# A change to a kernel

A Trainium2 kernel in Tile for eight cores. Each change is traced through the code before it is run; then its result is given, and at the end why.

## The inputs

From the reference program:

~~~python
D_MODEL = 1024
BATCH = 1
SEQ = 2048
DEPTH = 1
D_MIX = D_MODEL
D_A = D_MIX // 4
D_B = D_MIX // 4
D_C = D_MIX // 2
A_HEADS = 4
A_HEAD_DIM = D_A // A_HEADS
SGU_CHUNK = 128
CONV_WIDTH = 31
C_HEADS = 4
C_HEAD_DIM = D_C // C_HEADS
HGRN_CHUNK = 64
LN_EPS = 1e-5
DEEPNORM_ALPHA = (2 * DEPTH) ** 0.25
DEEPNORM_BETA = (8 * DEPTH) ** -0.25
SPLIT_SIZES = (D_A, D_A, D_A, D_B, D_B, D_B, D_C, D_C, D_C, D_C)
D_IN = 3 * D_A + 3 * D_B + 4 * D_C
kernel_name = "hybrid_sgu_conformer_hgrn2_deepnorm"
_first_inputs = setup_float32
_narrow_inputs = setup_float32
~~~

The reference program's inputs, by name, type and shape, before any split over the cores:

~~~text
x: bfloat16 [1, 2048, 1024]
w_in: bfloat16 [1, 1024, 3584]
sgu_ln_g: bfloat16 [1, 256]
sgu_ln_b: bfloat16 [1, 256]
sgu_w: bfloat16 [1, 4, 128, 128]
sgu_b: bfloat16 [1, 4, 128]
conv_w: bfloat16 [1, 31, 256]
conv_b: bfloat16 [1, 256]
conv_ln_g: bfloat16 [1, 256]
conv_ln_b: bfloat16 [1, 256]
hgrn_lb: bfloat16 [1, 512]
hgrn_norm_g: bfloat16 [1, 512]
w_out: bfloat16 [1, 1024, 1024]
post_ln_g: bfloat16 [1, 1024]
post_ln_b: bfloat16 [1, 1024]
~~~

## The kernel

This version passes the check below.

~~~python
import ml_dtypes
import numpy as np
import concourse.bass as bass
import concourse.tile as tile
from concourse import mybir
from concourse.libnrt import PhysicalAddress, get_dma_mask_from_physical
from concourse.replica_groups import logical_to_physical_core_id
F32 = mybir.dt.float32
BF = mybir.dt.bfloat16
U8 = mybir.dt.uint8
AF = mybir.ActivationFunctionType
ALU = mybir.AluOpType
ET = mybir.EngineType
ALPHA = 2.0 ** 0.25
EPS = 1e-5
GROUPS = [list(range(8))]
LEVELS = [1, 2, 4, 8, 16]
SEND_GROUPS = [[1], [4, 5], [2, 3, 6, 7]]
def input_shard_spec():
    return {}
def _consts():
    eye = np.eye(128, dtype=np.float32)
    m32 = np.zeros((128, 32), np.float32)
    m32[np.arange(128), np.arange(128) % 32] = 1.0
    f = np.concatenate([eye, np.triu(np.ones((128, 128), np.float32)), m32], axis=1).astype(ml_dtypes.bfloat16)
    m = np.zeros((128, len(LEVELS), 64), np.uint8)
    for li, h in enumerate(LEVELS):
        ts = [t for t in range(128) if (t // h) % 2 == 1]
        for j, t in enumerate(ts):
            lo = (t // (2 * h)) * 2 * h
            m[lo:lo + h, li, j] = 1
    mb = m.reshape(128, -1).view(ml_dtypes.bfloat16)
    return np.ascontiguousarray(np.concatenate([f, mb], axis=1))
def _route_to_rank0(arm, rank):
    base = arm.logical - arm.logical % 8
    dst = logical_to_physical_core_id(base, arm.node_id_4)
    src = logical_to_physical_core_id(base + rank, arm.node_id_4)
    return dst, get_dma_mask_from_physical(src, dst)
def kernel(tc, ins, outs):
    nc = tc.nc
    out = outs[0]
    x, w_in, w_out = ins["x"], ins["w_in"], ins["w_out"]
    v, s, g, te = nc.vector, nc.scalar, nc.gpsimd, nc.tensor
    NCST = 288 + len(LEVELS) * 32
    const_d = nc.inline_tensor(_consts(), name="const_c")
    with (
        tc.tile_pool(name="cst", bufs=1) as cst,
        tc.tile_pool(name="wts", bufs=1) as wts,
        tc.tile_pool(name="act", bufs=1) as act,
        tc.tile_pool(name="lvl", bufs=2) as lvl,
        tc.tile_pool(name="mp", bufs=3) as mp,
        tc.tile_pool(name="dr", bufs=1, space=bass.MemoryType.DRAM) as dr,
        tc.tile_pool(name="pj", bufs=2, space=bass.MemoryType.PSUM) as pj,
        tc.tile_pool(name="ps", bufs=2, space=bass.MemoryType.PSUM) as ps,
        tc.tile_pool(name="pz", bufs=1, space=bass.MemoryType.PSUM) as pz,
    ):
        kon = cst.tile([128, NCST], BF, name="kon")
        nc.scalar.dma_start(out=kon[:, 0:128], in_=const_d[:, 0:128])
        ident, caus, m32 = kon[:, 0:128], kon[:, 128:256], kon[:, 256:288]
        maskt = kon[:, 288:NCST].bitcast(U8).rearrange("p (l j) -> p l j", j=64)
        wg = {}
        win = w_in.rearrange("o (k p) e -> p (o k) e", p=128)
        wg["cf"] = wts.tile([128, 8, 512], BF, name="w_cf")
        nc.scalar.dma_start(out=wg["cf"][:, 0:4, 0:256], in_=win[:, 0:4, 2048:2304])
        s.preload_act_table_set("sigmoid_and_others")
        ones = cst.tile([128, 256], BF, name="ones")
        v.memset(ones[:], 1.0)
        xn = act.tile([128, 2, 1024], BF, name="xn")
        xh = act.tile([32, 1024], BF, name="xh")
        v.memset(xh[:].bitcast(F32), 0.0)
        cwr = cst.tile([64, 128], BF, name="cwr")
        v.memset(cwr[:].bitcast(F32), 0.0)
        vec = cst.tile([10, 128], BF, name="vec")
        for gi in range(8):
            na = 4 if gi < 7 else 3
            if gi % 2 == 0:
                eng = g
            else:
                eng = nc.scalar
            eng.dma_start(out=cwr[8 * gi:8 * gi + 8, 0:32 * na].rearrange("b (a c) -> b a c", c=32),
                          in_=ins["conv_w"][0, 4 * gi:4 * gi + na, :].rearrange("a (b c) -> b a c", c=32))
        g.dma_start(out=vec[0:2, :], in_=ins["conv_b"].rearrange("o (c p) -> (o c) p", p=128))
        g.dma_start(out=vec[2:4, :], in_=ins["conv_ln_g"].rearrange("o (c p) -> (o c) p", p=128))
        g.dma_start(out=vec[4:6, :], in_=ins["conv_ln_b"].rearrange("o (c p) -> (o c) p", p=128))
        g.dma_start(out=vec[6:10, :], in_=ins["hgrn_norm_g"].rearrange("o (c p) -> (o c) p", p=128))
        pid = nc.sync.partition_id()
        xrows = x.rearrange("b s d -> (b s) d")
        nc.sync.dma_start(out=xn[:, 0, :], in_=xrows[bass.ds(pid * 256, 128), :])
        nc.sync.dma_start(out=xn[:, 1, :], in_=xrows[bass.ds(pid * 256 + 128, 128), :])
        hoff = nc.sync.snap((pid + 7) % 8)
        def load_w(name, lo, n=512, parts=1, eng=nc.sync):
            t = wts.tile([128, 8, n], BF, name="w_" + name)
            m = n // parts
            for i in range(parts):
                eng.dma_start(out=t[:, :, i * m:(i + 1) * m], in_=win[:, :, lo + i * m:lo + (i + 1) * m])
            wg[name] = t
        one_n = cst.tile([128, 128], BF, name="one_n")
        v.memset(one_n[:], 1.0 / 128)
        one_c = cst.tile([128, 128], BF, name="one_c")
        v.memset(one_c[:], 1.0 / 256)
        epsc = cst.tile([128, 1], F32, name="epsc")
        v.memset(epsc[:], EPS)
        mhalf = cst.tile([128, 4], F32, name="mhalf")
        v.memset(mhalf[:], -0.5)
        sfx = act.tile([128, 4, 258], F32, name="sfx")
        v.memset(sfx[:, :, 256:258], 1.0)
        hb = act.tile([128, 2, 292], BF, name="hb")
        v.memset(hb[:, :, 288:292].bitcast(F32), 0.0)
        pre_s = act.tile([128, 8, 64], BF, name="pre_s")
        v.memset(pre_s[:, 0, :].bitcast(F32), 0.0)
        suf = act.tile([128, 4, 256], F32, name="suf")
        g.memset(suf[:], 1.0)
        xT = act.tile([128, 8, 288], BF, name="xT")
        fT = act.tile([128, 4, 256], F32, name="fT")
        pre = act.tile([128, 4, 256], BF, name="pre")
        kT = act.tile([128, 4, 256], BF, name="kT")
        qT = act.tile([128, 4, 256], BF, name="qT")
        kk = act.tile([128, 4, 256], BF, name="kk")
        qq = act.tile([128, 4, 256], BF, name="qq")
        V = act.tile([128, 2, 512], BF, name="V")
        P = act.tile([128, 8, 128], BF, name="P")
        P01 = act.tile([128, 4, 128], BF, name="P01")
        msg = act.tile([128, 8, 66], BF, name="msg")
        got = act.tile([128, 8, 66], BF, name="got")
        run = act.tile([128, 7, 64], F32, name="run")
        Sb = act.tile([128, 8, 64], BF, name="Sb")
        sg = act.tile([128, 2, 288], BF, name="sg")
        yT = act.tile([128, 8, 256], BF, name="yT")
        agT = act.tile([128, 2, 256], BF, name="agT")
        bgT = act.tile([128, 2, 256], BF, name="bgT")
        cgT = act.tile([128, 4, 256], BF, name="cgT")
        hs = act.tile([128, 8, 286], BF, name="hs")
        vg = act.tile([128, 2, 256], BF, name="vg")
        vn = act.tile([128, 2, 256], BF, name="vn")
        uT = act.tile([128, 2, 256], BF, name="uT")
        wT = cst.tile([128, 4, 128], BF, name="wT")
        vT = cst.tile([128, 10], F32, name="vT")
        vga = cst.tile([128, 4], F32, name="vga")
        cb = act.tile([128, 2, 256], BF, name="cb")
        cen = act.tile([128, 2, 256], BF, name="cen")
        every = [wts.tile([128, 8, 1024], BF, name=f"every{t}") for t in range(2)]
        own = pid == 0
        orow = out.rearrange("b (r t p) d -> p (b r) t d", r=8, t=2)
        hdr = dr.tile([256, 292], BF, name="hdr")
        def projT(name, b0, nb, off=32, n=256, pool=None, tag="pj"):
            p = (pool or pj).tile([128, nb, n], F32, tag=tag, name="p_" + name)
            for b in range(nb):
                for k in range(8):
                    te.matmul(p[:, b, :], lhsT=wg[name][:, k, (b0 + b) * 128:(b0 + b + 1) * 128],
                              rhs=xT[:, k, off:off + n], start=(k == 0), stop=(k == 7))
            return p
        def projN(name, t, lo, n):
            p = pj.tile([128, n], F32, tag="pj", name="pn_" + name)
            for k in range(8):
                te.matmul(p[:], lhsT=xT[:, k, 32 + t * 128:160 + t * 128], rhs=wg[name][:, k, lo:lo + n],
                          start=(k == 0), stop=(k == 7))
            return p
        with tc.collective(replica_groups=GROUPS, shared_outs=[got[:], Sb[:]] + [e[:, 1:8, :] for e in every], sems=14) as cc:
            with tc.manual_schedule():
                own_s = nc.scalar.snap(nc.scalar.partition_id()) == 0
                warm = pj.tile([128, 256], F32, tag="pj", name="p_warm")
                for _ in range(14):
                    te.matmul(warm[:], lhsT=ones[:, 0:128], rhs=ones[:], start=True, stop=True)
                nc.sync.dma_start(out=wg["cf"][:, 4:8, 0:256], in_=win[:, 4:8, 2048:2304])
                nc.sync.dma_start(out=wg["cf"][:, :, 256:512], in_=win[:, :, 2304:2560])
                nc.sync.dma_start(out=xh[:, :], in_=xrows[bass.ds(hoff * 256 + 224, 32), :], cond=(pid > 0))
                nc.sync.dma_start(out=kon[:, 128:NCST], in_=const_d[:, 128:NCST])
                load_w("cq", 1536, parts=2)
                load_w("bv", 768, parts=2)
                load_w("ci", 2560)
                load_w("auv", 0)
                load_w("ag", 512, 256)
                for t in range(2):
                    for half in range(2):
                        p = (pj if t == 0 else ps).tile([128, 4, 128], BF, tag="ps" if t else "pj", name="p_xt")
                        for k in range(4):
                            kx = half * 4 + k
                            te.transpose(p[:, k, :], xn[:, t, kx * 128:(kx + 1) * 128], ident)
                        v.tensor_copy(out=xT[:, half * 4:half * 4 + 4, 32 + t * 128:160 + t * 128], in_=p[:])
                T = {1: fT}
                def f_proj(hp):
                    if hp:
                        return projT("cf", hp * 2, 2)
                    p = pj.tile([128, 2, 256], F32, tag="pj", name="p_cf0")
                    for t in range(2):
                        for b in range(2):
                            for k in range(8):
                                te.matmul(p[:, b, t * 128:(t + 1) * 128], lhsT=wg["cf"][:, k, b * 128:(b + 1) * 128],
                                          rhs=xT[:, k, 32 + t * 128:160 + t * 128], start=(k == 0), stop=(k == 7))
                    return p
                def f_half(hp, p):
                    h2 = slice(hp * 2, hp * 2 + 2)
                    s.activation(out=fT[:, h2, :], in_=p[:], func=AF.Sigmoid)
                    s.activation(out=kT[:, h2, :], in_=p[:], func=AF.Sigmoid, scale=-1.0)
                    s.activation(out=pre[:, h2, :], in_=p[:], func=AF.Sigmoid)
                    for hd in range(hp * 2, hp * 2 + 2):
                        v.tensor_tensor_scan(out=sfx[:, hd, 0:256][:, ::-1], data0=fT[:, hd, ::-1], data1=ones[:],
                                             initial=1.0, op0=ALU.mult, op1=ALU.mult)
                    v.tensor_tensor(out=kk[:, h2, :], in0=kT[:, h2, :], in1=sfx[:, h2, 1:257], op=ALU.mult)
                p = f_proj(0)
                f_half(0, p)
                p1 = f_proj(1)
                pw = ps.tile([128, 64], BF, tag="ps", name="p_cw")
                te.transpose(pw[:], cwr[:], ident[0:64, 0:64])
                cwT = cst.tile([128, 64], BF, name="cwT")
                v.tensor_scalar(out=cwT[:], in0=pw[:], scalar1=0.5, scalar2=None, op0=ALU.mult)
                wst = cst.tile([128, 64, 32], BF, name="wst")
                g.tensor_tensor(out=wst[:], in0=m32.unsqueeze(1).broadcast_to([128, 64, 32]),
                                in1=cwT[:].unsqueeze(2).broadcast_to([128, 64, 32]), op=ALU.mult)
                f_half(1, p1)
                s.preload_act_table_set("silu_and_others")
                p = ps.tile([128, 8, 32], BF, tag="ps", name="p_xt")
                for k in range(8):
                    te.transpose(p[:, k, :], xh[:, k * 128:(k + 1) * 128], ident[0:32, 0:32])
                v.tensor_copy(out=xT[:, :, 0:32], in_=p[:])
                for l in range(1, 8):
                    tl = act.tile([128, 4, 256 >> l], F32 if l == 7 else BF, name=f"T{l}")
                    pv_ = T[1 << (l - 1)][:].rearrange("p h (b two) -> p h b two", two=2)
                    v.tensor_tensor(out=tl[:], in0=pv_[:, :, :, 0], in1=pv_[:, :, :, 1], op=ALU.mult)
                    T[1 << l] = tl
                for u in range(2):
                    v.tensor_copy(out=msg[:, u::2, 64:66].bitcast(F32), in_=sfx[:, :, 0:1])
                for hp in range(2):
                    p = projT("cq", hp * 2, 2)
                    s.activation(out=qT[:, hp * 2:hp * 2 + 2, :], in_=p[:], func=AF.Silu)
                Ms, pend = {}, {}
                def views(h):
                    return lambda ap: ap[:].rearrange("p n (b two h) -> p n b two h", two=2, h=h)
                def up(h):
                    bv, nb = views(h), 128 // h
                    M = mp.tile([128, 4, 256], BF, name="M")
                    Ms[h] = M
                    Mv, prev, sufv, qv, kv = bv(M), bv(pre), bv(suf), bv(qT), bv(kT)
                    if h == 1:
                        g.tensor_copy(out=Mv[:, :, :, 0, :], in_=kv[:, :, :, 0, :])
                        g.tensor_copy(out=sufv[:, :, :, 0, :], in_=prev[:, :, :, 1, :])
                    else:
                        g.tensor_tensor(out=Mv[:, :, :, 0, :], in0=kv[:, :, :, 0, :], in1=sufv[:, :, :, 0, :], op=ALU.mult)
                    v.tensor_tensor(out=Mv[:, :, :, 1, :], in0=qv[:, :, :, 1, :], in1=prev[:, :, :, 1, :], op=ALU.mult)
                    if h < 128:
                        Tv = T[h][:].rearrange("p n (b two) -> p n b two", two=2)
                        if h > 1:
                            g.tensor_tensor(out=sufv[:, :, :, 0, :], in0=sufv[:, :, :, 0, :],
                                            in1=Tv[:, :, :, 1].unsqueeze(3).broadcast_to([128, 4, nb, h]), op=ALU.mult)
                        v.tensor_tensor(out=prev[:, :, :, 1, :], in0=prev[:, :, :, 1, :],
                                        in1=Tv[:, :, :, 0].unsqueeze(3).broadcast_to([128, 4, nb, h]), op=ALU.mult)
                    else:
                        v.tensor_tensor(out=qq[:, :, 0:128], in0=qT[:, :, 0:128], in1=pre[:, :, 0:128], op=ALU.mult)
                def gram(h):
                    M = Ms[h]
                    if h < 32:
                        pm = ps.tile([128, 8, 64], F32, tag="ps", name="p_m")
                        for t in range(2):
                            for hd in range(4):
                                r = M[:, hd, t * 128:(t + 1) * 128].rearrange("p (b two h) -> p b two h", two=2, h=h)[:, :, 1, :]
                                te.matmul(pm[:, t * 4 + hd, :], lhsT=M[:, hd, t * 128:(t + 1) * 128], rhs=r, start=True, stop=True)
                    elif h < 128:
                        pm = ps.tile([128, 8, 64], F32, tag="ps", name="p_m")
                        for b in range(64 // h):
                            lo = 2 * h * b
                            for t in range(2):
                                for hd in range(4):
                                    te.matmul(pm[lo:lo + h, t * 4 + hd, 0:h], lhsT=M[:, hd, t * 128 + lo:t * 128 + lo + h],
                                              rhs=M[:, hd, t * 128 + lo + h:t * 128 + lo + 2 * h], start=True, stop=True, tile_position=(0, lo))
                    else:
                        pm = ps.tile([128, 4, 128], F32, tag="ps", name="p_m2")
                        for hd in range(4):
                            te.matmul(pm[:, hd, :], lhsT=M[:, hd, 0:128], rhs=M[:, hd, 128:256], start=True, stop=True)
                    pend[h] = pm
                def merge(h):
                    pm = pend[h]
                    if h < 32:
                        Pv = P[:].rearrange("p n (b two h) -> p n b two h", two=2, h=h)[:, :, :, 1, :]
                        mk = maskt[:, LEVELS.index(h), :].rearrange("p (b h) -> p b h", h=h).unsqueeze(1).broadcast_to([128, 8, 64 // h, h])
                        v.copy_predicated(out=Pv, mask=mk, data=pm[:].rearrange("p n (b h) -> p n b h", h=h))
                    elif h < 128:
                        for b in range(64 // h):
                            lo = 2 * h * b
                            s.copy(out=P[lo:lo + h, :, lo + h:lo + 2 * h], in_=pm[lo:lo + h, :, 0:h])
                    else:
                        s.copy(out=P01[:], in_=pm[:])
                        for hd in range(4):
                            s.activation(out=qq[:, hd, 128:256], in_=Ms[128][:, hd, 128:256], func=AF.Copy, scale=T[128][:, hd, 0:1])
                def diag(t):
                    pd = ps.tile([128, 4, 128], F32, tag="ps", name="p_d")
                    for h in range(4):
                        te.matmul(pd[:, h, :], lhsT=kT[:, h, t * 128:(t + 1) * 128], rhs=qT[:, h, t * 128:(t + 1) * 128], start=True, stop=True)
                    v.tensor_tensor(out=P[:, t * 4:t * 4 + 4, :], in0=pd[:], in1=ident.unsqueeze(1).broadcast_to([128, 4, 128]), op=ALU.mult)
                sgp = []
                def glu(c):
                    p = projT("bv", 2 + c, 1, off=0, n=288)
                    s.activation(out=sg[:, c, :], in_=p[:, 0, :], func=AF.Tanh, scale=0.5)
                def val(c):
                    sgp.append(projT("bv", c, 1, off=0, n=288, pool=pz, tag=f"z0{c}"))
                def hmul(c):
                    v.scalar_tensor_tensor(out=hb[:, c, 0:288], in0=sg[:, c, :], scalar=1.0, in1=sgp[c][:, 0, :], op0=ALU.add, op1=ALU.mult)
                def ci(t):
                    p = projN("ci", t, 0, 512)
                    s.copy(out=V[:, t, :], in_=p[:])
                def vgate(t):
                    p = projN("auv", t, 256, 256)
                    s.activation(out=vg[:, t, :], in_=p[:], func=AF.Gelu_apprx_tanh)
                glu(0)
                up(1)
                diag(0)
                diag(1)
                glu(1)
                gram(1)
                up(2)
                merge(1)
                val(0)
                gram(2)
                up(4)
                merge(2)
                val(1)
                hmul(0)
                gram(4)
                up(8)
                hmul(1)
                merge(4)
                load_w("bg", 1280, 256)
                load_w("cg", 3072)
                nc.sync.dma_start(out=hdr[:].rearrange("(c p) t -> p c t", p=128), in_=hb[:])
                sw = cst.tile([128, 4, 128], BF, name="sw")
                nc.sync.dma_start(out=sw[:], in_=ins["sgu_w"].rearrange("o h t s -> t (o h) s"))
                lng = cst.tile([128, 256], BF, name="lng")
                lnb = cst.tile([128, 256], BF, name="lnb")
                nc.sync.dma_start(out=lng[:], in_=ins["sgu_ln_g"].broadcast_to([128, 256]))
                nc.sync.dma_start(out=lnb[:], in_=ins["sgu_ln_b"].broadcast_to([128, 256]))
                for a in range(4):
                    nc.sync.dma_start(out=hs[32 * a:32 * a + 32, :, :], in_=hdr[:].rearrange("(b c) t -> c b t", c=32)[:, :, a:a + 286])
                bsb = cst.tile([128, 2, 128], BF, name="bsb")
                for h in range(4):
                    nc.sync.dma_start(out=bsb[64 * (h % 2):64 * (h % 2) + 64, h // 2, :],
                                      in_=ins["sgu_b"][0, h:h + 1, :].broadcast_to([64, 128]))
                ci(0)
                pk = pz.tile([128, 8, 128], BF, tag="z10", name="p_k")
                for hd in range(4):
                    for t in range(2):
                        te.transpose(pk[:, hd * 2 + t, :], kk[:, hd, t * 128:(t + 1) * 128], ident)
                kn = act.tile([128, 8, 128], BF, name="kn")
                s.copy(out=kn[:, 0:4, :], in_=pk[:, 0:4, :])
                s.copy(out=kn[:, 4:8, :], in_=pk[:, 4:8, :])
                gram(8)
                up(16)
                merge(8)
                ci(1)
                s.preload_act_table_set("gelu_apprx_tanh_and_others")
                gram(16)
                up(32)
                merge(16)
                vgate(0)
                pS = pz.tile([128, 4, 128], F32, tag="z11", name="p_S")
                for hd in range(4):
                    for t in range(2):
                        te.matmul(pS[:, hd, :], lhsT=kn[:, hd * 2 + t, :], rhs=V[:, t, hd * 128:(hd + 1) * 128], start=(t == 0), stop=(t == 1))
                s.copy(out=msg[:, :, 0:64], in_=pS[:].rearrange("p h (u v) -> p (h u) v", u=2))
                gram(32)
                merge(32)
                up(64)
                inc = cc.remote_dma_broadcast_einops(got[:], msg[:], remote_sem=cc.sems[0], rearrange="R P S F -> S P R F")
                cc.wait_inc(cc.sems[0], inc, acquire=[got[:]])
                wo = wts.tile([128, 8, 1024], BF, name="wo")
                wor = w_out.rearrange("o (k p) e -> p (o k) e", p=128)
                g.dma_start(out=wo[:, 0:4, :], in_=wor[:, 0:4, :])
                vgate(1)
                gram(64)
                merge(64)
                up(128)
                pv = pz.tile([128, 10], BF, tag="z10", name="p_v")
                te.transpose(pv[:], vec[:], ident[0:10, 0:10])
                v.tensor_copy(out=vT[:], in_=pv[:])
                v.tensor_scalar(out=vga[:], in0=vT[:, 6:10], scalar1=1.0 / ALPHA, scalar2=None, op0=ALU.mult)
                p = projT("auv", 0, 2)
                s.activation(out=uT[:], in_=p[:], func=AF.Gelu_apprx_tanh)
                s.preload_act_table_set("silu_and_others")
                mva = act.tile([128, 2, 2], F32, name="mva")
                for t in range(2):
                    st = act.tile([128, 6], F32, name=f"st{t}")
                    v.bn_stats(out=st[:], in_=vg[:, t, :])
                    v.bn_aggr(out=mva[:, t, :], in_=st[:])
                v.tensor_scalar(out=mva[:, :, 1], in0=mva[:, :, 1], scalar1=EPS, scalar2=None, op0=ALU.add)
                g.tensor_tensor(out=mva[:, :, 1], in0=mva[:, :, 1], in1=mhalf[:, 0:2], op=ALU.pow)
                v.tensor_copy(out=run[:, 0, :], in_=got[:, 0, 0:64])
                for j in range(1, 7):
                    v.scalar_tensor_tensor(out=run[:, j, :], in0=run[:, j - 1, :], scalar=got[:, j, 64:66].bitcast(F32),
                                           in1=got[:, j, 0:64], op0=ALU.mult, op1=ALU.add)
                v.tensor_copy(out=pre_s[:, 1:8, :], in_=run[:])
                inc = cc.remote_dma_broadcast_einops(Sb[:], pre_s[:], remote_sem=cc.sems[1], rearrange="R P S F -> S P R F")
                cc.wait_inc(cc.sems[1], inc, acquire=[Sb[:]])
                g.dma_start(out=wo[:, 4:8, :], in_=wor[:, 4:8, :])
                pg = cst.tile([128, 1024], BF, name="pg")
                pb = cst.tile([128, 1024], BF, name="pb")
                g.dma_start(out=pg[:], in_=ins["post_ln_g"].broadcast_to([128, 1024]))
                g.dma_start(out=pb[:], in_=ins["post_ln_b"].broadcast_to([128, 1024]))
                for t in range(2):
                    v.tensor_scalar(out=vn[:, t, :], in0=vg[:, t, :], scalar1=mva[:, t, 0:1], scalar2=mva[:, t, 1:2], op0=ALU.subtract, op1=ALU.mult)
                v.tensor_tensor(out=vn[:], in0=vn[:], in1=lng[:].unsqueeze(1).broadcast_to([128, 2, 256]), op=ALU.mult)
                v.tensor_tensor(out=vn[:], in0=vn[:], in1=lnb[:].unsqueeze(1).broadcast_to([128, 2, 256]), op=ALU.add)
                v.tensor_scalar(out=bsb[:], in0=bsb[:], scalar1=1.0 / ALPHA, scalar2=None, op0=ALU.mult)
                pc = pz.tile([128, 2, 256], F32, tag="z11", name="p_c")
                for c in range(2):
                    for gi in range(8):
                        for i in range(4):
                            cb_ = c * 4 + i
                            te.matmul(pc[32 * i:32 * i + 32, c, :], lhsT=wst[:, gi * 8 + cb_, :], rhs=hs[:, cb_, 2 + 4 * gi:258 + 4 * gi],
                                      start=(gi == 0), stop=(gi == 7), tile_position=(0, 32 * i))
                gram(128)
                for c in range(2):
                    s.activation(out=cb[:, c, :], in_=pc[:, c, :], func=AF.Identity, bias=vT[:, c:c + 1])
                pw = pz.tile([128, 4, 128], BF, tag="z10", name="p_w")
                for h in range(4):
                    te.transpose(pw[:, h, :], sw[:, h, :], ident)
                def gate_mm(name, t):
                    nb = wg[name].shape[2] // 128
                    p = pj.tile([128, nb, 128], F32, tag="pj", name=f"p_{name}{t}")
                    for b in range(nb):
                        for k in range(8):
                            te.matmul(p[:, b, :], lhsT=wg[name][:, k, b * 128:(b + 1) * 128],
                                      rhs=xT[:, k, 32 + t * 128:160 + t * 128], start=(k == 0), stop=(k == 7))
                    return p
                def gate_act(p, t, dst):
                    s.activation(out=dst[:, :, t * 128:(t + 1) * 128], in_=p[:], func=AF.Silu)
                def gate(name, t, dst):
                    gate_act(gate_mm(name, t), t, dst)
                def a_gate(t):
                    cs = slice(t * 128, (t + 1) * 128)
                    gate("ag", t, agT)
                    g.tensor_tensor(out=agT[:, :, cs], in0=agT[:, :, cs], in1=uT[:, :, cs], op=ALU.mult)
                pmx = {}
                def sgu_mm(t):
                    pm = pz.tile([128, 2, 128], F32, tag="z10", name="p_mx")
                    for pr in range(2):
                        for hh in range(2):
                            hd = pr * 2 + hh
                            te.matmul(pm[64 * hh:64 * hh + 64, pr, :], lhsT=vn[:, t, hd * 64:(hd + 1) * 64], rhs=wT[:, hd, :], start=True, stop=True)
                    pmx[t] = pm
                def y_a(t):
                    cs = slice(t * 128, (t + 1) * 128)
                    tmp = lvl.tile([128, 2, 128], BF, name="tmpa")
                    v.tensor_tensor(out=tmp[:], in0=pmx[t][:], in1=bsb[:], op=ALU.add)
                    v.tensor_tensor(out=yT[:, 0:2, cs], in0=tmp[:], in1=agT[:, :, cs], op=ALU.mult)
                Sv = Sb[:].rearrange("p (h u) v -> p h (u v)", u=2)
                po, osq, og, rsb, zp = {}, {}, {}, {}, {}
                def o_mm(t):
                    p = ps.tile([128, 4, 128], F32, tag="ps", name="p_o")
                    for hd in range(4):
                        vs = slice(hd * 128, (hd + 1) * 128)
                        te.matmul(p[:, hd, :], lhsT=V[:, 0, vs], rhs=(P01 if t else P)[:, hd, :], start=True, stop=False, skip_group_check=True)
                        if t:
                            te.matmul(p[:, hd, :], lhsT=V[:, 1, vs], rhs=P[:, 4 + hd, :], start=False, stop=False, skip_group_check=True)
                        te.matmul(p[:, hd, :], lhsT=Sv[:, hd, :], rhs=qq[:, hd, t * 128:(t + 1) * 128], start=False, stop=True, skip_group_check=True)
                    po[t] = p
                    osq[t] = lvl.tile([128, 4, 128], BF, name="osq")
                    s.activation(out=osq[t][:], in_=p[:], func=AF.Square)
                def o_ms(t):
                    pm = pz.tile([128, 4], F32, tag="z11", name="p_ms")
                    for hd in range(4):
                        te.matmul(pm[:, hd:hd + 1], lhsT=osq[t][:, hd, :], rhs=one_n[:, 0:1], start=True, stop=True)
                    ms = act.tile([128, 4], F32, name=f"ms{t}")
                    rsb[t] = act.tile([128, 4], BF, name=f"rsb{t}")
                    v.tensor_scalar(out=ms[:], in0=pm[:], scalar1=EPS, scalar2=None, op0=ALU.add)
                    g.tensor_tensor(out=rsb[t][:], in0=ms[:], in1=mhalf[:], op=ALU.pow)
                def o_gate(t):
                    cs = slice(t * 128, (t + 1) * 128)
                    og[t] = lvl.tile([128, 4, 128], BF, name="og")
                    for hd in range(4):
                        v.scalar_tensor_tensor(out=og[t][:, hd, :], in0=po[t][:, hd, :], scalar=vga[:, hd:hd + 1], in1=cgT[:, hd, cs], op0=ALU.mult, op1=ALU.mult)
                def o_out(t):
                    cs = slice(t * 128, (t + 1) * 128)
                    pr_ = pz.tile([128, 4, 128], F32, tag="z11", name="p_r")
                    for hd in range(4):
                        te.matmul(pr_[:, hd, :], lhsT=rsb[t][:, hd:hd + 1].broadcast_to([128, 128]), rhs=ident, start=True, stop=True)
                    v.tensor_tensor(out=yT[:, 4:8, cs], in0=og[t][:], in1=pr_[:], op=ALU.mult)
                def z_mm(t, ks, first=False, last=False):
                    for n in range(2):
                        if first:
                            zp[t, n] = (pz.tile([128, 512], F32, tag=f"z0{n}", name="p_z") if t == 0 else
                                        pj.tile([128, 512], F32, tag="pj", name="p_z"))
                        p = zp[t, n]
                        nq = 2 if last and n else 1
                        w = 512 // nq
                        for q in range(nq):
                            for k in ks:
                                te.matmul(p[:, q * w:(q + 1) * w], lhsT=yT[:, k, t * 128:(t + 1) * 128],
                                          rhs=wo[:, k, n * 512 + q * w:n * 512 + (q + 1) * w],
                                          start=(first and k == ks[0]), stop=(last and k == ks[-1]), skip_group_check=True)
                        if first:
                            for b in range(4):
                                te.matmul(p[:, b * 128:(b + 1) * 128], lhsT=xT[:, n * 4 + b, 32 + t * 128:160 + t * 128], rhs=ident,
                                          start=False, stop=False, skip_group_check=True)
                def norm(t, between=None):
                    st = act.tile([128, 4, 6], F32, name=f"fst{t}")
                    mv = act.tile([128, 2], F32, name=f"fmv{t}")
                    ve = act.tile([128, 3], F32, name=f"fve{t}")
                    for q in range(4):
                        v.bn_stats(out=st[:, q, :], in_=zp[t, q // 2][:, (q % 2) * 256:(q % 2 + 1) * 256])
                    v.bn_aggr(out=mv[:], in_=st[:].rearrange("p a b -> p (a b)"))
                    v.tensor_scalar(out=ve[:, 0:1], in0=mv[:, 1:2], scalar1=EPS / ALPHA ** 2, scalar2=None, op0=ALU.add)
                    g.tensor_tensor(out=ve[:, 1:2], in0=ve[:, 0:1], in1=mhalf[:, 0:1], op=ALU.pow)
                    h = [slice(0, 512), slice(512, 1024)]
                    o = [every[t][:, 0, h[n]] for n in range(2)]
                    v.scalar_tensor_tensor(out=o[0], in0=zp[t, 0][:], scalar=mv[:, 0:1], in1=pg[:, h[0]], op0=ALU.subtract, op1=ALU.mult)
                    v.scalar_tensor_tensor(out=ve[:, 2:3], in0=mv[:, 0:1], scalar=-1.0, in1=ve[:, 1:2], op0=ALU.mult, op1=ALU.mult)
                    for q in (2, 3):
                        s.activation(out=every[t][:, 0, q * 256:q * 256 + 256], in_=zp[t, 1][:, q * 256 - 512:q * 256 - 256],
                                     func=AF.Identity, scale=ve[:, 1:2], bias=ve[:, 2:3])
                    v.scalar_tensor_tensor(out=o[0], in0=o[0], scalar=ve[:, 1:2], in1=pb[:, h[0]], op0=ALU.mult, op1=ALU.add)
                    if between:
                        between()
                    for q in (2, 3):
                        e, hq = every[t][:, 0, q * 256:q * 256 + 256], slice(q * 256, q * 256 + 256)
                        v.tensor_tensor(out=e, in0=e, in1=pg[:, hq], op=ALU.mult)
                        v.tensor_tensor(out=e, in0=e, in1=pb[:, hq], op=ALU.add)
                def send(pi):
                    t, lo, hi = pieces[pi]
                    for arm in tc.SwitchCoreId([ET.Pool], n=256):
                        r_ = arm.logical % 8
                        if r_ == 0:
                            if pi == 0:
                                cc.wait_entry_barrier(synchronizes=[e[:, 1:8, :] for e in every])
                            for gi, grp in enumerate(SEND_GROUPS):
                                n = sum(bin(_route_to_rank0(arm, q)[1]).count("1") for q in grp)
                                cc.wait_inc(cc.sems[2 + 3 * pi + gi], n, acquire=[every[t][:, q, lo:hi] for q in grp])
                            continue
                        dst, mask = _route_to_rank0(arm, r_)
                        pa = PhysicalAddress.from_phys(dst, node_id=arm.node_id_4)
                        gi = [r_ in grp for grp in SEND_GROUPS].index(True)
                        cc.remote_dma(every[t][:, r_, lo:hi], every[t][:, 0, lo:hi], remote_sem=cc.sems[2 + 3 * pi + gi],
                                      pid=pa.pnc, routing_id=pa.rid, dma_engine_mask=mask)
                pieces = [(t, lo, lo + 512) for t in range(2) for lo in (0, 512)]
                def y_b(t):
                    cs = slice(t * 128, (t + 1) * 128)
                    v.scalar_tensor_tensor(out=yT[:, 2:4, cs], in0=bgT[:, :, cs], scalar=1.0 / ALPHA, in1=cb[:, :, cs], op0=ALU.mult, op1=ALU.mult)
                a_gate(0)
                pm = pz.tile([128, 256], F32, tag="z00", name="p_mean")
                for c in range(2):
                    te.matmul(pm[:], lhsT=one_c[:], rhs=cb[:, c, :], start=(c == 0), stop=(c == 1))
                v.tensor_tensor(out=cen[:], in0=cb[:], in1=pm[:].unsqueeze(1).broadcast_to([128, 2, 256]), op=ALU.subtract)
                v.scalar_tensor_tensor(out=wT[:], in0=pw[:], scalar=1.0 / ALPHA, in1=caus.unsqueeze(1).broadcast_to([128, 4, 128]), op0=ALU.mult, op1=ALU.mult)
                csq = act.tile([128, 2, 256], BF, name="csq")
                s.activation(out=csq[:], in_=cen[:], func=AF.Square)
                gate("bg", 0, bgT)
                o_mm(0)
                sgu_mm(0)
                pvr = pz.tile([128, 2], F32, tag="z01", name="p_var")
                for t in range(2):
                    for c in range(2):
                        te.matmul(pvr[:, t:t + 1], lhsT=csq[:, c, t * 128:(t + 1) * 128], rhs=one_c[:, 0:1], start=(c == 0), stop=(c == 1))
                bve = act.tile([128, 2], F32, name="bve")
                brs = act.tile([128, 2], BF, name="brs")
                v.tensor_scalar(out=bve[:], in0=pvr[:], scalar1=EPS, scalar2=None, op0=ALU.add)
                g.tensor_tensor(out=brs[:], in0=bve[:], in1=mhalf[:, 0:2], op=ALU.pow)
                y_a(0)
                a_gate(1)
                merge(128)
                o_ms(0)
                prb = pz.tile([128, 256], F32, tag="z10", name="p_rb")
                for t in range(2):
                    te.matmul(prb[:, t * 128:(t + 1) * 128], lhsT=brs[:, t:t + 1].broadcast_to([128, 128]), rhs=ident, start=True, stop=True)
                v.tensor_tensor(out=cen[:], in0=cen[:], in1=prb[:].unsqueeze(1).broadcast_to([128, 2, 256]), op=ALU.mult)
                for c in range(2):
                    s.activation(out=cb[:, c, :], in_=cen[:, c, :], func=AF.Silu, scale=vT[:, 2 + c:3 + c], bias=vT[:, 4 + c:5 + c])
                gate("cg", 0, cgT)
                y_b(0)
                o_gate(0)
                z_mm(0, [0, 1], first=True)
                o_out(0)
                o_mm(1)
                sgu_mm(1)
                z_mm(0, [2, 3])
                o_ms(1)
                y_a(1)
                z_mm(0, [4, 5, 6, 7], last=True)
                gate("bg", 1, bgT)
                pcg = gate_mm("cg", 1)
                norm(0, between=lambda: y_b(1))
                gate_act(pcg, 1, cgT)
                for pi in range(2):
                    send(pi)
                o_gate(1)
                z_mm(1, [0, 1], first=True)
                o_out(1)
                z_mm(1, [2, 3])
                z_mm(1, [4, 5, 6, 7], last=True)
                norm(1)
                for pi in range(2, 4):
                    send(pi)
        ov = out.rearrange("o (a c b t p) d -> p (o a) c b t d", a=2, c=2, b=2, t=2)
        srcs = [(0, 0, 0, 1), (0, 0, 1, 1), (1, 0, 0, 2), (0, 1, 0, 2), (1, 1, 0, 2)]
        first = [(si, pi) for si in range(2) for pi in range(2)]
        rest = [(si, pi) for pi in range(2) for si in range(2, 5)]
        for eng, o_, lst in ((nc.sync, own, [(si, 0, pi) for si, pi in first + rest] + [(si, 1, 0) for si in range(5)]),
                             (nc.scalar, own_s, [(si, 1, 1) for si in range(5)])):
            for si, t, pi in lst:
                a, c, b, n = srcs[si]
                _, lo, hi = pieces[2 * t + pi]
                q = 4 * a + 2 * c + b
                eng.dma_start(out=ov[:, a, c, b:b + n, t, lo:hi], in_=every[t][:, q:q + n, lo:hi], cond=o_)
~~~

## The check

Each version is built for the chip and then run in the instruction-level simulator with its race detector on. The run must end, and the outputs must be finite and agree with the reference within bounds. A version can fail by a data race, a semaphore race, a deadlock, NaN or inf, wrong values, a read of memory that it has not written, or a refusal by the build. The simulator fills memory that was never written with NaN and refuses most reads of bytes that still belong to an earlier tile. Tile gives a tile its slot at its first write; tiles of one tag take their slots in the order in which the code first writes them, while other ready work may be reordered; a deadlock over slots is found when the kernel is built.

## Change 1, to the kernel above

~~~diff
--- before.py
+++ after.py
@@ -15,7 +15,7 @@
 EPS = 1e-5
 GROUPS = [list(range(8))]
 LEVELS = [1, 2, 4, 8, 16]
-SEND_GROUPS = [[1], [4, 5], [2, 3, 6, 7]]
+SEND_GROUPS = [[[1], [4, 5], [2, 3, 6, 7]], [[1], [4, 5], [2, 6], [3, 7]]]
 def input_shard_spec():
     return {}
 def _consts():
@@ -149,13 +149,13 @@
                     te.matmul(p[:, b, :], lhsT=wg[name][:, k, (b0 + b) * 128:(b0 + b + 1) * 128],
                               rhs=xT[:, k, off:off + n], start=(k == 0), stop=(k == 7))
             return p
-        def projN(name, t, lo, n):
-            p = pj.tile([128, n], F32, tag="pj", name="pn_" + name)
+        def projN(name, t, lo, n, pool=None, tag="pj"):
+            p = (pool or pj).tile([128, n], F32, tag=tag, name="pn_" + name)
             for k in range(8):
                 te.matmul(p[:], lhsT=xT[:, k, 32 + t * 128:160 + t * 128], rhs=wg[name][:, k, lo:lo + n],
                           start=(k == 0), stop=(k == 7))
             return p
-        with tc.collective(replica_groups=GROUPS, shared_outs=[got[:], Sb[:]] + [e[:, 1:8, :] for e in every], sems=14) as cc:
+        with tc.collective(replica_groups=GROUPS, shared_outs=[got[:], Sb[:]] + [e[:, 1:8, :] for e in every], sems=16) as cc:
             with tc.manual_schedule():
                 own_s = nc.scalar.snap(nc.scalar.partition_id()) == 0
                 warm = pj.tile([128, 256], F32, tag="pj", name="p_warm")
@@ -291,12 +291,18 @@
                     p = projT("bv", 2 + c, 1, off=0, n=288)
                     s.activation(out=sg[:, c, :], in_=p[:, 0, :], func=AF.Tanh, scale=0.5)
                 def val(c):
-                    sgp.append(projT("bv", c, 1, off=0, n=288, pool=pz, tag=f"z0{c}"))
+                    sgp.append(projT("bv", c, 1, off=0, n=288))
                 def hmul(c):
                     v.scalar_tensor_tensor(out=hb[:, c, 0:288], in0=sg[:, c, :], scalar=1.0, in1=sgp[c][:, 0, :], op0=ALU.add, op1=ALU.mult)
                 def ci(t):
-                    p = projN("ci", t, 0, 512)
+                    p = projN("ci", t, 0, 512, pool=pz, tag=f"z0{t}")
                     s.copy(out=V[:, t, :], in_=p[:])
+                zp = {}
+                def z_res(t):
+                    for n in range(2):
+                        pool, tag = (pz, f"z0{n}") if t == 0 else (ps, "ps") if n == 0 else (pz, "z11")
+                        zp[t, n] = pool.tile([128, 512], F32, tag=tag, name="p_z")
+                        s.copy(out=zp[t, n][:], in_=xn[:, t, n * 512:(n + 1) * 512])
                 def vgate(t):
                     p = projN("auv", t, 256, 256)
                     s.activation(out=vg[:, t, :], in_=p[:], func=AF.Gelu_apprx_tanh)
@@ -366,6 +372,7 @@
                 vgate(1)
                 gram(64)
                 merge(64)
+                z_res(0)
                 up(128)
                 pv = pz.tile([128, 10], BF, tag="z10", name="p_v")
                 te.transpose(pv[:], vec[:], ident[0:10, 0:10])
@@ -441,12 +448,12 @@
                     v.tensor_tensor(out=tmp[:], in0=pmx[t][:], in1=bsb[:], op=ALU.add)
                     v.tensor_tensor(out=yT[:, 0:2, cs], in0=tmp[:], in1=agT[:, :, cs], op=ALU.mult)
                 Sv = Sb[:].rearrange("p (h u) v -> p h (u v)", u=2)
-                po, osq, og, rsb, zp = {}, {}, {}, {}, {}
+                po, osq, og, rsb = {}, {}, {}, {}
                 def o_mm(t):
                     p = ps.tile([128, 4, 128], F32, tag="ps", name="p_o")
                     for hd in range(4):
                         vs = slice(hd * 128, (hd + 1) * 128)
-                        te.matmul(p[:, hd, :], lhsT=V[:, 0, vs], rhs=(P01 if t else P)[:, hd, :], start=True, stop=False, skip_group_check=True)
+                        te.matmul(p[:, hd, :], lhsT=V[:, 0, vs], rhs=(P01 if t else P)[:, hd, :], start=(hd == 0), stop=False, skip_group_check=True)
                         if t:
                             te.matmul(p[:, hd, :], lhsT=V[:, 1, vs], rhs=P[:, 4 + hd, :], start=False, stop=False, skip_group_check=True)
                         te.matmul(p[:, hd, :], lhsT=Sv[:, hd, :], rhs=qq[:, hd, t * 128:(t + 1) * 128], start=False, stop=True, skip_group_check=True)
@@ -454,7 +461,7 @@
                     osq[t] = lvl.tile([128, 4, 128], BF, name="osq")
                     s.activation(out=osq[t][:], in_=p[:], func=AF.Square)
                 def o_ms(t):
-                    pm = pz.tile([128, 4], F32, tag="z11", name="p_ms")
+                    pm = pz.tile([128, 4], F32, tag="z10", name="p_ms")
                     for hd in range(4):
                         te.matmul(pm[:, hd:hd + 1], lhsT=osq[t][:, hd, :], rhs=one_n[:, 0:1], start=True, stop=True)
                     ms = act.tile([128, 4], F32, name=f"ms{t}")
@@ -468,15 +475,12 @@
                         v.scalar_tensor_tensor(out=og[t][:, hd, :], in0=po[t][:, hd, :], scalar=vga[:, hd:hd + 1], in1=cgT[:, hd, cs], op0=ALU.mult, op1=ALU.mult)
                 def o_out(t):
                     cs = slice(t * 128, (t + 1) * 128)
-                    pr_ = pz.tile([128, 4, 128], F32, tag="z11", name="p_r")
+                    pr_ = pz.tile([128, 4, 128], F32, tag="z10" if t else "z11", name="p_r")
                     for hd in range(4):
-                        te.matmul(pr_[:, hd, :], lhsT=rsb[t][:, hd:hd + 1].broadcast_to([128, 128]), rhs=ident, start=True, stop=True)
+                        te.matmul(pr_[:, hd, :], lhsT=rsb[t][:, hd:hd + 1].broadcast_to([128, 128]), rhs=ident, start=(hd == 0), stop=True, skip_group_check=True)
                     v.tensor_tensor(out=yT[:, 4:8, cs], in0=og[t][:], in1=pr_[:], op=ALU.mult)
-                def z_mm(t, ks, first=False, last=False):
+                def z_mm(t, ks, last=False):
                     for n in range(2):
-                        if first:
-                            zp[t, n] = (pz.tile([128, 512], F32, tag=f"z0{n}", name="p_z") if t == 0 else
-                                        pj.tile([128, 512], F32, tag="pj", name="p_z"))
                         p = zp[t, n]
                         nq = 2 if last and n else 1
                         w = 512 // nq
@@ -484,11 +488,7 @@
                             for k in ks:
                                 te.matmul(p[:, q * w:(q + 1) * w], lhsT=yT[:, k, t * 128:(t + 1) * 128],
                                           rhs=wo[:, k, n * 512 + q * w:n * 512 + (q + 1) * w],
-                                          start=(first and k == ks[0]), stop=(last and k == ks[-1]), skip_group_check=True)
-                        if first:
-                            for b in range(4):
-                                te.matmul(p[:, b * 128:(b + 1) * 128], lhsT=xT[:, n * 4 + b, 32 + t * 128:160 + t * 128], rhs=ident,
-                                          start=False, stop=False, skip_group_check=True)
+                                          start=False, stop=(last and k == ks[-1]), skip_group_check=True)
                 def norm(t, between=None):
                     st = act.tile([128, 4, 6], F32, name=f"fst{t}")
                     mv = act.tile([128, 2], F32, name=f"fmv{t}")
@@ -519,21 +519,22 @@
                         if r_ == 0:
                             if pi == 0:
                                 cc.wait_entry_barrier(synchronizes=[e[:, 1:8, :] for e in every])
-                            for gi, grp in enumerate(SEND_GROUPS):
+                            for gi, grp in enumerate(SEND_GROUPS[t]):
                                 n = sum(bin(_route_to_rank0(arm, q)[1]).count("1") for q in grp)
-                                cc.wait_inc(cc.sems[2 + 3 * pi + gi], n, acquire=[every[t][:, q, lo:hi] for q in grp])
+                                cc.wait_inc(cc.sems[sem0[pi] + gi], n, acquire=[every[t][:, q, lo:hi] for q in grp])
                             continue
                         dst, mask = _route_to_rank0(arm, r_)
                         pa = PhysicalAddress.from_phys(dst, node_id=arm.node_id_4)
-                        gi = [r_ in grp for grp in SEND_GROUPS].index(True)
-                        cc.remote_dma(every[t][:, r_, lo:hi], every[t][:, 0, lo:hi], remote_sem=cc.sems[2 + 3 * pi + gi],
+                        gi = [r_ in grp for grp in SEND_GROUPS[t]].index(True)
+                        cc.remote_dma(every[t][:, r_, lo:hi], every[t][:, 0, lo:hi], remote_sem=cc.sems[sem0[pi] + gi],
                                       pid=pa.pnc, routing_id=pa.rid, dma_engine_mask=mask)
+                sem0 = [2, 5, 8, 12]
                 pieces = [(t, lo, lo + 512) for t in range(2) for lo in (0, 512)]
                 def y_b(t):
                     cs = slice(t * 128, (t + 1) * 128)
                     v.scalar_tensor_tensor(out=yT[:, 2:4, cs], in0=bgT[:, :, cs], scalar=1.0 / ALPHA, in1=cb[:, :, cs], op0=ALU.mult, op1=ALU.mult)
                 a_gate(0)
-                pm = pz.tile([128, 256], F32, tag="z00", name="p_mean")
+                pm = pz.tile([128, 256], F32, tag="z11", name="p_mean")
                 for c in range(2):
                     te.matmul(pm[:], lhsT=one_c[:], rhs=cb[:, c, :], start=(c == 0), stop=(c == 1))
                 v.tensor_tensor(out=cen[:], in0=cb[:], in1=pm[:].unsqueeze(1).broadcast_to([128, 2, 256]), op=ALU.subtract)
@@ -543,7 +544,7 @@
                 gate("bg", 0, bgT)
                 o_mm(0)
                 sgu_mm(0)
-                pvr = pz.tile([128, 2], F32, tag="z01", name="p_var")
+                pvr = pz.tile([128, 2], F32, tag="z11", name="p_var")
                 for t in range(2):
                     for c in range(2):
                         te.matmul(pvr[:, t:t + 1], lhsT=csq[:, c, t * 128:(t + 1) * 128], rhs=one_c[:, 0:1], start=(c == 0), stop=(c == 1))
@@ -564,13 +565,14 @@
                 gate("cg", 0, cgT)
                 y_b(0)
                 o_gate(0)
-                z_mm(0, [0, 1], first=True)
+                z_mm(0, [0, 1])
                 o_out(0)
                 o_mm(1)
                 sgu_mm(1)
                 z_mm(0, [2, 3])
+                z_res(1)
+                y_a(1)
                 o_ms(1)
-                y_a(1)
                 z_mm(0, [4, 5, 6, 7], last=True)
                 gate("bg", 1, bgT)
                 pcg = gate_mm("cg", 1)
@@ -579,7 +581,7 @@
                 for pi in range(2):
                     send(pi)
                 o_gate(1)
-                z_mm(1, [0, 1], first=True)
+                z_mm(1, [0, 1])
                 o_out(1)
                 z_mm(1, [2, 3])
                 z_mm(1, [4, 5, 6, 7], last=True)
@@ -587,13 +589,12 @@
                 for pi in range(2, 4):
                     send(pi)
         ov = out.rearrange("o (a c b t p) d -> p (o a) c b t d", a=2, c=2, b=2, t=2)
-        srcs = [(0, 0, 0, 1), (0, 0, 1, 1), (1, 0, 0, 2), (0, 1, 0, 2), (1, 1, 0, 2)]
-        first = [(si, pi) for si in range(2) for pi in range(2)]
-        rest = [(si, pi) for pi in range(2) for si in range(2, 5)]
-        for eng, o_, lst in ((nc.sync, own, [(si, 0, pi) for si, pi in first + rest] + [(si, 1, 0) for si in range(5)]),
-                             (nc.scalar, own_s, [(si, 1, 1) for si in range(5)])):
-            for si, t, pi in lst:
-                a, c, b, n = srcs[si]
+        own_, r1, g45, g23, g67, g26, g37 = [(0, 0, slice(0, 1)), (0, 0, slice(1, 2)), (1, 0, slice(0, 2)), (0, 1, slice(0, 2)),
+                                             (1, 1, slice(0, 2)), (slice(0, 2), 1, 0), (slice(0, 2), 1, 1)]
+        t0 = [(src, 0, pi) for src in (own_, r1) for pi in range(2)] + [(src, 0, pi) for pi in range(2) for src in (g45, g23, g67)]
+        t1 = [[(src, 1, pi) for src in (own_, r1, g45, g26, g37)] for pi in range(2)]
+        for eng, o_, lst in ((nc.sync, own, t0 + t1[0]), (nc.scalar, own_s, t1[1])):
+            for (a, c, b), t, pi in lst:
                 _, lo, hi = pieces[2 * t + pi]
-                q = 4 * a + 2 * c + b
-                eng.dma_start(out=ov[:, a, c, b:b + n, t, lo:hi], in_=every[t][:, q:q + n, lo:hi], cond=o_)
+                ev = every[t][:].rearrange("p (a c b) d -> p a c b d", a=2, c=2)
+                eng.dma_start(out=ov[:, a, c, b, t, lo:hi], in_=ev[:, a, c, b, lo:hi], cond=o_)
~~~

### Trace

1. Diff, in order:
   - `SEND_GROUPS` is now indexed by t; for t=1 it has four groups.
   - `projN` takes a pool and tag.
   - `sems=14` becomes 16.
   - `val` moves from z00/z01 to pj, and `ci` from pj to z00/z01.
   - New `z_res(t)` has ScalarE copy `xn` into the `p_z` banks (z00/z01 for t=0, ps and z11 for t=1), called after `merge(64)` and after `z_mm(0, [2, 3])`.
   - `zp` is created earlier.
   - `o_mm` and `o_out` start only at `hd == 0`.
   - `p_ms` moves to z10 and `p_r` for t=1 to z10.
   - `z_mm` never starts and loses the identity matmuls.
   - `sem0` replaces `2 + 3 * pi`.
   - `p_mean` and `p_var` move to z11.
   - `y_a(1)` precedes `o_ms(1)`.
   - The output DMAs are re-indexed.

2. PSUM space. The pj pool has 2 banks, ps has 2, and pz has four tags of one bank each: 8 banks. `ci` needs [128,512] F32, which is 2 KiB, one bank. `val` needs 288 × 4 = 1152 bytes, so it fits.

3. The pj queue. The order is glu(0), glu(1), val(0), val(1), vgate(0). val(0) needs glu(0)'s slot, which its Tanh frees; val(1) needs glu(1)'s. vgate(0) comes long after `hmul(0)`. Does anything wait in a circle? `hmul(0)` needs only `sg` and val(0), both earlier, and no pj tile stands between val(1) and `hmul(1)`. No cycle forms.

4. Seeding z00 and z01 for t=0. The Trainium skill's PSUM page states that ScalarE writes neither set nor clear written-bits, and that a matmul without start adds where the bit is set and overwrites where it is clear. A seed of x therefore survives only if all 512 columns are set. The last TensorE writer of z00 before `zp[0,0]` is ci(0): `te.matmul(p[:], ...)` over 512 columns with M=128, starting at k=0. That clears the bank and then sets every column in all four quadrants. z01 has ci(1) likewise. `p_mean` and `p_var` now use z11. The copy waits for the ci tile's reader `s.copy(out=V...)` and precedes z_mm(0) as a tracked write. The seed is added to.

5. Value and legality of the seed. The identity matmuls gave x rows t*128.., columns n*512..; `xn[:, t, n*512:(n+1)*512]` is the same [128,512] block in bf16. `xn` is written only by its two loads. The output is F32, a 4-byte PSUM write that ScalarE may make. Scale 1 matches the former ident product.

6. z11 for t=1. First writes run pS, p_c, p_mean, p_var, p_r(0), zp[1,1]. p_mean needs `cb`, hence both reads of p_c. p_var follows the subtraction that reads p_mean; p_r(0) follows `bve`; `zp[1,1]` follows the yT product that reads p_r(0). p_r(0) starts at hd=0 only: the bank's bits clear, columns 0–127 are set, then hd=1..3 find clear bits and overwrite, setting 128–511. MATMULs start and complete in program order according to the TensorE page, so hd=0 precedes the rest. All 512 columns end set, with M=128. Had every hd started, only 384–511 would remain; the edit avoids that.

7. ps for t=1. The late ps tiles are p_m2 (gram(128)), p_o(0), p_o(1), zp[1,0]. Does zp[1,0] land on p_o(0)'s bank? p_o(0) ends with all columns set: hd=0 starts, each later V matmul overwrites clear bits, and the Sv matmul adds. p_m2 starts for each hd and so leaves only 384–511 set; landing there would drop x from three quarters of the columns. p_m2 and p_o(0) hold the two slots together, say A and B. `merge(128)` frees A well before `o_gate(0)` frees B, and o_mm(1) comes after both. If slots rotate or the earliest freed goes first, p_o(1) takes A, and since p_o(1) lives until `o_gate(1)`, zp[1,0] must take B. Only a pool that hands out the latest freed slot would reverse this. The printed lines do not show that choice, so the risk remains, but rotation is the reading the release order supports.

8. o_mm values. At t=0, hd=1: the V matmul overwrites and Sv adds. At t=1 there is V0 with start only for hd=0, then V1, then Sv; hd=2 overwrites with V0 and adds two more. No later start falls in the bank, and the sums of earlier heads stay. An unstarted matmul onto clear bits does not add the old tile's bytes.

9. z10. The order is p_v, p_w, p_mx(0), p_ms(0), p_rb, p_mx(1), p_ms(1), p_r(1). p_ms(0) follows `y_a(0)`, the reader of p_mx(0). p_rb follows the `ms` read. p_mx(1) follows the `cen` product. p_ms(1) must wait for `y_a(1)`, which the diff now puts ahead of it; had the old order stayed, o_ms(1) would have waited on a later VectorE instruction. `y_a(1)` needs agT from a_gate(1) and p_mx(1), both earlier. p_r(1) follows `ms` of o_ms(1). The order is consistent.

10. ScalarE at z_res(1) waits for `o_gate(0)` and for the o_out(0) product, both VectorE instructions earlier in the code. Those need cgT and `rsb`, already issued, and nothing they need stands behind the copies. z_mm(1) comes later still. ps has no later tile. No deadlock.

11. z_mm. With `start=False` throughout, t=0 adds k = 0..7 on the seed; for n=1 the last call splits into two 256-column halves, all bits set. t=1 is the same. The removed `first` branch carried only allocation, start and residual; z_res supplies allocation and residual, the earlier bits stand in for the start. `skip_group_check=True` stays.

12. Semaphores. Pieces 0 and 1 use 2–4 and 5–7, piece 2 uses 8–11, piece 3 uses 12–15; 0 and 1 serve the broadcasts. That is 16, none shared. Senders index the same `SEND_GROUPS[t]` and `sem0[pi]` as rank 0, and the awaited n sums the masks of exactly that group. For piece 3, ranks 3 and 7 raise 12+3=15. `sem0` is bound before the first `send` call.

13. Output. q = 4a+2c+b in `ev`. g26 is a=0:2, c=1, b=0, hence 2 and 6; g37 gives 3 and 7; g45 gives 4 and 5; g23 and g67 follow. For t=1 the five sources cover 0,1,4,5,2,6,3,7 once. Shapes agree, [128,2,512] on both sides (own and r1 are [128,1,512]), and the row is r*256+t*128+p. Each read except own's lies within acquired ranges of one group, or, for g23 and g67, within the t=0 group [2,3,6,7].

14. Weighing. No race, cycle, uncovered byte or miscounted semaphore came up. The riskiest new access is the unstarted accumulation onto ScalarE's seed in `zp[1,0]`; it rests on p_o(0)'s `start=(hd == 0)` having left the whole bank set and on p_o(1) holding the other slot. The last TensorE writers of the other three banks before the seed, ci(0), ci(1) and p_r(0), leave those banks' bits whole. The forecast is a pass, with wrong values through slot choice as the remaining risk.

Verdict before the run: it passes the check (chance of passing: 79 in 100).

### Result

The version passed the check.

## Why change 1 passed

A near version deadlocked:

~~~text
concourse.bass_interp.DeadlockException: Deadlock detected!
Tile p_ms_968 (needed by I-969, InstMatmult from kernel.py::466) is waiting for a slot of tag 'z10' of pool 'pz' (bufs=1); all of that tag's slots are held by p_mx_955.
If the tiles on a line above must be live at the same time, raise bufs= for their tag or give some of them another tag.
Core 0, ins I-970, InstMatmult from kernel.py::466 deadlocked waiting for instruction I-969, InstMatmult from kernel.py::466 to start in instruction I-970
Core 0, ins I-971, InstMatmult from kernel.py::466 deadlocked waiting for instruction I-969, InstMatmult from kernel.py::466 to start in instruction I-971
[cut]
~~~

From that version to this one:

~~~diff
--- before.py
+++ after.py
@@ -572,6 +572,6 @@
                 z_mm(0, [2, 3])
                 z_res(1)
+                y_a(1)
                 o_ms(1)
-                y_a(1)
                 z_mm(0, [4, 5, 6, 7], last=True)
                 gate("bg", 1, bgT)
~~~

The change moves `p_ms` from z11 to z10, a tag with one slot that `p_mx` also uses. In the code order, `sgu_mm(1)` first writes `p_mx`, and its only reader is `y_a(1)`: `in0=pmx[t][:]`. Slots of a tag go out in the order in which the code first writes the tiles, so `p_ms` for t=1 can have z10 only once `y_a(1)` has read.

The line that keeps this right is `y_a(1)` placed before `o_ms(1)`. The near version had them the other way round, and its message shows the result: "Tile p_ms_968 ... is waiting for a slot of tag 'z10' of pool 'pz' (bufs=1); all of that tag's slots are held by p_mx_955".

In the near version the wait closes on itself through VectorE: `o_ms(1)` issues `v.tensor_scalar(out=ms[:], in0=pm[:]...)`, which needs `p_ms`, ahead of the `y_a(1)` instruction on the same in-order engine that would free `p_mx`. The cut message does not print that pair; the code does: both are `v.` instructions, and everything else that `y_a(1)` reads is produced earlier. The two-line swap is the whole difference. In the earlier passing kernel `p_ms` had z11, so the same order was harmless.

The rule comes from the message and the stated slot order; VectorE's strict FIFO comes from the Trainium skill's PSUM page.

On a chip. No chip run of this version is shown, and a pass in the simulator leaves that open.

The trace in hindsight. The forecast was right. Step 9 decided it: it names the swap and says that in the old order "o_ms(1) would have waited on a later VectorE instruction", which the near version's deadlock bears out.

No step that decides the result is found false. In step 7, "Only a pool that hands out the latest freed slot would reverse this" is too narrow: a pool that always gives out one particular slot when both are free could also hand p_o(0)'s bank to p_o(1).

Step 7 rested on a guess about slots: "rotation is the reading the release order supports". Its other case would have `zp[1,0]` seeded over a bank in which only columns 384–511 are set. The simulator follows the written-bits, so in that case x would have been lost from columns 0–383 of that bank and the values would have been wrong. The pass therefore bears out that `zp[1,0]` did not land on `p_m2`'s bits, though it does not show by what rule the pool chose the slot.

The semaphore recount holds: 2 for broadcasts, 3 + 3 + 4 + 4 for pieces, 16 in all.

To carry over. When a PSUM tile moves to a one-slot tag in a manually ordered kernel, check that the previous tile's last reader is issued before any instruction on that reader's engine that needs the new tile.
